# A change to a kernel

A Trainium2 kernel in raw Bass. Each change is traced through the code before it is run; then its result is given, and at the end why.

## The inputs

From the reference program:

~~~python
D_MODEL = 1024
BATCH = 1
SEQ = 1024
DEPTH = 1
DEC_BATCH = 1
DEC_SEQ = 64
PAST_LEN = 512
CHUNK = 64
D_A = 512
D_B = 512
CONV_A = 31
CONV_B = 3
D_FF = 2816
CONV_F = 3
D_IN = 2 * D_A + 3 * D_B + 2 * D_MODEL
RMS_EPS = 1e-6
LN_EPS = 1e-5
kernel_name = "gated_parallel_conv_streaming_encoder"
_drawn_inputs = setup_inputs
def setup_inputs(seed: int = 0) -> dict:
    key = jax.random.key(seed)
    ks = jax.random.split(key, 24)
    f32 = jnp.float32
    nrm = lambda k, shape, s: jax.random.normal(k, shape, f32) * s
    return {
        "x_prompt": nrm(ks[0], (BATCH, SEQ, D_MODEL), 1.0),
        "x_sample": nrm(ks[1], (DEC_BATCH, DEC_SEQ, D_MODEL), 1.0),
        "cache_conv_a": nrm(ks[2], (DEPTH, DEC_BATCH, CONV_A - 1, D_A), 0.5),
        "cache_conv_b": nrm(ks[3], (DEPTH, DEC_BATCH, CONV_B - 1, D_B), 0.5),
        "cache_ffn_conv": nrm(ks[4], (DEPTH, DEC_BATCH, CONV_F - 1, D_FF), 0.5),
        "norm1_g": 1.0 + nrm(ks[5], (DEPTH, D_MODEL), 0.02),
        "w_in": nrm(ks[6], (DEPTH, D_MODEL, D_IN), D_MODEL ** -0.5),
        "b_gate": nrm(ks[7], (DEPTH, 2 * D_MODEL), 0.02),
        "dw_a": nrm(ks[8], (DEPTH, CONV_A, D_A), CONV_A ** -0.5),
        "b_dw_a": nrm(ks[9], (DEPTH, D_A), 0.02),
        "ln_a_g": 1.0 + nrm(ks[10], (DEPTH, D_A), 0.02),
        "ln_a_b": nrm(ks[11], (DEPTH, D_A), 0.02),
        "w_a_out": nrm(ks[12], (DEPTH, D_A, D_MODEL), D_A ** -0.5),
        "dw_b": nrm(ks[13], (DEPTH, CONV_B, D_B), CONV_B ** -0.5),
        "w_b_out": nrm(ks[14], (DEPTH, D_B, D_MODEL), D_B ** -0.5),
        "w_o": nrm(ks[15], (DEPTH, D_MODEL, D_MODEL), D_MODEL ** -0.5),
        "norm2_g": 1.0 + nrm(ks[16], (DEPTH, D_MODEL), 0.02),
        "w_up": nrm(ks[17], (DEPTH, D_MODEL, 2 * D_FF), D_MODEL ** -0.5),
        "dw_f": nrm(ks[18], (DEPTH, CONV_F, D_FF), CONV_F ** -0.5),
        "w_down": nrm(ks[19], (DEPTH, D_FF, D_MODEL), D_FF ** -0.5),
        "final_g": 1.0 + nrm(ks[20], (D_MODEL,), 0.02),
    }
def setup_inputs(seed=0):
    import zlib
    import numpy as np
    out = dict(_drawn_inputs(seed))
    spreads = {}
    factors = {'b_gate': 8.0,
     'b_dw_a': 4.783,
     'ln_a_g': 7.39,
     'ln_a_b': 8.0,
     'norm2_g': 2.858,
     'final_g': 8.677,
     'cache_conv_b': 3.299}
    for name, (base, spread) in spreads.items():
        noise = np.random.default_rng([zlib.crc32(name.encode()), seed]).standard_normal(out[name].shape)
        drawn = base * np.exp(spread * noise) if base else spread * noise
        out[name] = __import__('jax').numpy.asarray(drawn.astype(out[name].dtype))
    for name, factor in factors.items():
        out[name] = (out[name] * factor).astype(out[name].dtype)
    return out
~~~

## The kernel

This version passes the check below. Parts that the changes do not touch are left out, as marked.

~~~python
from contextlib import ExitStack
import concourse.bass as bass
from concourse import mybir
F32 = mybir.dt.float32
F32R = mybir.dt.float32r
ALU = mybir.AluOpType
ACT = mybir.ActivationFunctionType
P = 128
CHUNKS = 3
def streaming_encoder(nc: bass.Bass, ins, outs):
    D = ins["x_prompt"].shape[2]
    NP = ins["x_prompt"].shape[1]
    NS = ins["x_sample"].shape[1]
    TAPS_A, DA = ins["dw_a"].shape[1:]
    TAPS_B, DB = ins["dw_b"].shape[1:]
    TAPS_F, DF = ins["dw_f"].shape[1:]
    RMS_EPS, LN_EPS = 1e-6, 1e-5
    KD, KA, KB, KF = D // P, DA // P, DB // P, DF // P
    HA, H = TAPS_A - 1, TAPS_B - 1
    assert TAPS_F == TAPS_B == 3 and KA == KB == 4 and KD == 8 and KF % 2 == 0
    P0 = 2 * H
    S0 = P0 + NP
    W = S0 + NS
    CW = W // CHUNKS
    assert CW * CHUNKS == W and CW % 2 == 0 and CW <= 512
    UW = 2 * HA + NP + NS
    CVW = UW - HA
    US = 2 * HA + NP
    CS = HA + NP
    TILES = [(0, r, P, P0 + r) for r in range(0, NP, P)] + [(1, 0, NS, S0)]
    NT = len(TILES)
    SW = NT * P
    T3 = NT // CHUNKS
# ... lines 34 to 39 stand in the diff
    N_P2 = N_P1 + 2 * KD
    N_WO = N_P2 + 2 * KD
    N_F = N_WO + KD
    G = KF // 2
    X_A, Y_A = 0, NT // 2
    X_B, Y_B = X_A + KA, Y_A + KA
    X_P1, Y_P1 = X_B + 3 * KB // 2, Y_B + 3 * KB // 2
    X_P2, Y_P2 = X_P1 + KD, Y_P1 + KD
    X_WO, Y_WO = X_P2 + KD, Y_P2 + KD
    X_F0, Y_F0 = X_WO + KD // 2, Y_WO + KD // 2
    X_F1, Y_F1 = X_F0 + 2, Y_F0 + 2
    X_DL = X_F1 + 2 * (G - 1)
    S_COLS = (NT + 1) // 2
    S_MEAN = S_COLS + 1
# ... lines 54 to 61 left out
    HN, MH, MW = (W - P0) // 2, KD // 2, KD // 2 * P
# ... lines 63 to 65 left out
    ND = len(DOWN)
# ... lines 67 to 80 left out
        pack_rows.append(sum(r for _, r in pack))
        assert pack_rows[-1] <= P and n % 2 == 0
        for name, rows in pack:
            C[name] = n
            n += rows
    NC = n
# ... lines 87 to 97 left out
    h_hi, h_at = place("h_hi", [P, KD, W], F32R)
    h_lo, _ = place("h_lo", [P, KD, W], F32R)
    cols, _ = place("cols", [P, NC], F32)
    ident, _ = place("ident", [P, P], F32)
    ones, _ = place("ones", [P, P], F32)
    state, _ = place("state", [P, 2 * H * (KB + KF) + 2 * HA * KA], F32)
    state_rows, _ = place("state_rows", [P, 4, P], F32)
    stats, _ = place("stats", [P, 64], F32)
    q_hi, q_at = place("q_hi", [P, KA, W], F32R)
    q_lo, _ = place("q_lo", [P, KA, W], F32R)
    mid, mid_at = place("mid", [P, KD * W], F32)
    res, _ = place("res", [P, KD * W], F32)
    w_raw, w_raw_at = place("w_raw", [P, 2, KD * P], F32)
    w_hi, _ = place("w_hi", [P, 2, KD * P], F32R)
    w_lo, w_lo_at = place("w_lo", [P, 2, KD * P], F32R)
    t0, _ = place("t0", [P, W], F32)
    t1, _ = place("t1", [P, W], F32)
    xr, _ = place("xr", [P, 3 * D], F32)
    U_AT = KD * W - KA * UW
    u_in = mid[:, U_AT:].rearrange("p (c n) -> p c n", c=KA)
    merged = mid[:, :].rearrange("p (c n) -> p c n", c=KD)
    XHAT = 4
    assert XHAT * D <= U_AT
    out_rows, _ = place("out_rows", [P, NT, D], F32, h_at)
    cv = res[:, 0:KA * CVW].rearrange("p (c n) -> p c n", c=KA)
    EA = KA * CVW
    EB = EA + CVW
    EC = EB + SW
# ... lines 126 to 132 stand in the diff
    diag = xr[:, SW:2 * SW]
    sq2 = xr[:, 0:SW]
    here = [q_at]
    def stack(name, shape, dtype, over=None):
        size = 4
        for n in shape[1:]:
            size *= n
        offset = here[0]
        if over is None:
            here[0] += -(-size // 32) * 32
            assert here[0] <= nc.sbuf_usable_end
        else:
            offset = over
        return nc.alloc_sbuf_tensor_at(name, shape, dtype, offset=offset), offset
    qk, qk_at = stack("qk", [P, 2, W], F32)
    qk_lo, _ = stack("qk_lo", [P, 2, W], F32R, qk_at)
    qt, qt_at = stack("qt", [P, 3, HN], F32)
    qt_lo, _ = stack("qt_lo", [P, 3, HN], F32R, qt_at)
    qb_hi, qb_at = stack("qb_hi", [P, 7, HN], F32R)
    sum7, _ = stack("sum7", [P, MH, HN], F32)
    wk, wk_at = stack("wk", [P, 4, MW], F32)
    wk_lo, _ = stack("wk_lo", [P, 4, MW], F32R, wk_at)
    ws, ws_at = stack("ws", [P, 3, MW], F32)
    ws_lo, _ = stack("ws_lo", [P, 3, MW], F32R, ws_at)
    wb_hi, wb_at = stack("wb_hi", [P, 7, MW], F32R)
    assert here[0] <= mid_at + 4 * KD * W
    wf_lo, _ = stack("wf_lo", [P, 2, KD * P], F32R, w_raw_at)
    here[0] = w_lo_at
    tf0, _ = stack("tf0", [P, W], F32)
    tf1, _ = stack("tf1", [P, W], F32)
    rb2_t, _ = stack("rb2", [P, W], F32)
    sum1, _ = stack("sum1", [P, MH, HN], F32)
    sum6, _ = stack("sum6", [P, MH, HN], F32)
    qf_hi, _ = stack("qf_hi", [P, 2, W], F32R, qk_at)
    qf_lo, _ = stack("qf_lo", [P, 2, W], F32R, qb_at)
    ac_t, _ = stack("ac", [P, W], F32, qt_at)
    wd_hi, _ = stack("wd_hi", [P, 2, D], F32R, wb_at)
    gf_t, _ = stack("gf_row", [P, D], F32, ws_at)
    sq_out, _ = stack("sq_out", [P, D], F32, h_at + 4 * NT * D)
    rb2, sl, ac, gf_row = rb2_t[:, :], tf1[:, :], ac_t[:, :], gf_t[:, :]
    wd_raw = wk[:, :, :].rearrange("p b c -> p (b c)")
    ss, ms, rs = stats[:, 0:NT], stats[:, NT:2 * NT], stats[:, 2 * NT:3 * NT]
    m9, r9 = stats[:, 3 * NT:4 * NT], stats[:, 4 * NT:5 * NT]
    half = stats[:, 5 * NT:6 * NT]
    ST_B = 2 * HA * KA
    ST_F = ST_B + 2 * H * KB
    def every(ap, first, count, step, k):
        return ap[:, first:first + count * step].rearrange("p (r c) -> p r c", c=step)[:, :, bass.ds(k, 1)]
    def col(name, k):
        return cols[:, bass.ds(C[name] + k, 1)]
    with ExitStack() as ctx:
        XYS = ctx.enter_context(nc.psum_tensor("XYS", [P, 2 * CHUNKS + 2, 512], F32))
        X, Y, S = XYS[:, 0:CHUNKS, :], XYS[:, CHUNKS:2 * CHUNKS, :], XYS[:, 2 * CHUNKS:, :]
        S_flat = S[:, :, :].rearrange("p b n -> p (b n)")
        def sem(name):
            return ctx.enter_context(nc.semaphore(name))
# ... lines 189 to 194 stand in the diff
        x_out, y_out, s_out = sem("x_out"), sem("y_out"), sem("s_out")
        unit_done, down_done, s_full, xt_done = sem("unit_done"), sem("down_done"), sem("s_full"), sem("xt_done")
        whi_done, wlo_done = sem("whi_done"), sem("wlo_done")
        wdhi_done, wdlo_done, ws_done = sem("wdhi_done"), sem("wdlo_done"), sem("ws_done")
        qt_done, qbhi_done, qblo_done = sem("qt_done"), sem("qbhi_done"), sem("qblo_done")
        sums_zero, down_added, block_done = sem("sums_zero"), sem("down_added"), sem("block_done")
        hhi_done, hlo_done = sem("hhi_done"), sem("hlo_done")
        qhi_done, qlo_done = sem("qhi_done"), sem("qlo_done")
        const_done, mean_done, rs_done, pads_done = sem("const_done"), sem("mean_done"), sem("rs_done"), sem("pads_done")
        warm = sem("warm")
        ss_done, sq_done, silu_done, state_done = sem("ss_done"), sem("sq_done"), sem("silu_done"), sem("state_done")
        xhat_done, hist_done, u_part, tap_done = sem("xhat_done"), sem("hist_done"), sem("u_part"), sem("tap_done")
        b_step, ln_step, prod_done, stat_step = sem("b_step"), sem("ln_step"), sem("prod_done"), sem("stat_step")
        f_step, y_done = sem("f_step"), sem("y_done")
        wo_part, added_part = sem("wo_part"), sem("added_part")
        value_part, ac_part, qhi_part, qlo_part = sem("value_part"), sem("ac_part"), sem("qhi_part"), sem("qlo_part")
        last_added = sem("last_added")
        def last_wo(c):
            return (wo_part, c + 1) if c < CHUNKS - 1 else (unit_done, N_F)
        def last_wo_added(c):
            return (added_part, c + 1) if c < CHUNKS - 1 else (y_out, Y_F0)
        LAST_BANKS = 4
        TURN_BEFORE = [(1, 1), (1, 3), (1, 7), (2, 1), (2, 4), (2, 6)]
        JOIN_AFTER = [(0, 2), (0, 5)]
        NORM_AFTER = [(1, 4), (1, 6), (2, 2), (2, 4)]
        def rows3(ap):
            return ap.rearrange("p (c n) -> p c n", c=CHUNKS)
        def bank(b):
            return b[:, :, 0:CW]
# ... lines 224 to 232 stand in the diff
        w_in_cols = ins["w_in"].rearrange("l (k p) c -> p (l k) c", p=P)
        w_a_cols = ins["w_a_out"].rearrange("l (k p) c -> p (l k) c", p=P)
        w_b_cols = ins["w_b_out"].rearrange("l (k p) c -> p (l k) c", p=P)
        w_o_cols = ins["w_o"].rearrange("l (k p) c -> p (l k) c", p=P)
        w_up_cols = ins["w_up"].rearrange("l (k p) c -> p (l k) c", p=P)
        w_down_rows = ins["w_down"].rearrange("l (g k p) c -> (l g) p k c", p=P, k=2)
        x_rows = [ins["x_prompt"].rearrange("b s d -> (b s) d"), ins["x_sample"].rearrange("b s d -> (b s) d")]
        y_rows = [outs["y_prompt"].rearrange("b s d -> (b s) d"), outs["y_sample"].rearrange("b s d -> (b s) d")]
        AG, AV = DA, 0
        BG, BC, BV = 2 * DA, 2 * DA + DB, 2 * DA + 2 * DB
        GA = 2 * DA + 3 * DB
        GB = GA + D
        block = ctx.enter_context(nc.Block())
        @block.sync
        def _(sp):
            def x_load(t):
                g, r, rows, _ = TILES[t]
                if t >= 3:
                    sp.wait_ge(xhat_done, t - 2)
                    sp.wait_ge(ss_done, t - 2)
                sp.dma_start(x_slot[t % 3][0:rows, :], x_rows[g][r:r + rows, :]).then_inc(x_in[t % 3], 16)
            def load(src, c, n0, per=0, i=0, first=False):
                s, k = n0 % 2, src.shape[1]
                if not first:
                    n = n0 + per * i
                    sp.wait_ge(wlo_done, n - 1)
# ... lines 259 to 265 stand in the diff
            x_load(3)
            load(w_in_cols, AV, 1, first=True)
            for t in range(4, NT):
                x_load(t)
            for k, pack in enumerate(PACKS):
                r = 0
                for name, rows in pack:
                    src = ins[name]
                    dims = " ".join("abcd"[:len(src.shape) - 1])
                    src = src.rearrange(f"{dims} (k p) -> ({dims} k) p", p=P)
                    sp.dma_start(packs[r:r + rows, k, :], src).then_inc(params_in, 16)
                    r += rows
            with sp.Fori(2, KA + 1) as j:
                load(w_in_cols, AG - P + P * j, N_A - 2, 2, j)
                load(w_in_cols, AV - P + P * j, N_A - 1, 2, j)
            with sp.Fori(0, KB // 2) as b:
# ... lines 282 to 285 left out
            for n0, gate, proj in ((N_P1, GB, w_b_cols), (N_P2, GA, w_a_cols)):
                with sp.Fori(1, KD // 2 + 1) as i:
# ... lines 288 to 294 left out
            def load_up(c, n0, i=0, in_place=True):
                s = n0 % 2
                if in_place:
                    sp.wait_ge(unit_done, n0 - 1 + 4 * i)
                else:
                    sp.wait_ge(wlo_done, n0 - 1)
# ... lines 301 to 309 left out
            sp.wait_ge(hlo_done, KD)
            load_down(0)
            load_up(DF + P, N_F + 3)
            with sp.Fori(1, G) as i:
# ... lines 314 to 316 left out
                sp.wait_ge(down_done, ND * i)
                load_down(i)
                load_up(DF + 2 * P * i + P, N_F + 3, i)
            sp.dma_start(gf_row, ins["final_g"].rearrange("(a d) -> a d", a=1).to_broadcast([P, D])).then_inc(gf_in, 16)
            n_out = 0
            sp.wait_ge(s_out, S_STATE + 1)
            for s, group in enumerate(("p", "s")):
                sp.dma_start(outs[f"new_conv_a_{group}"].rearrange("l b r (c p) -> (l b r c) p", p=P),
                             state_rows[0:HA * KA, s, :]).then_inc(stored, 16)
                sp.dma_start(outs[f"new_conv_b_{group}"].rearrange("l b r (c p) -> (l b r c) p", p=P),
                             state_rows[s * H * KB:(s + 1) * H * KB, 2, :]).then_inc(stored, 16)
            sp.wait_ge(s_out, S_FST + 1)
# ... lines 329 to 331 left out
            for t, (g, r, rows, _) in enumerate(TILES):
                sp.wait_ge(y_done, t + 1)
                sp.dma_start(y_rows[g][r:r + rows, :], out_rows[0:rows, t, :]).then_inc(stored, 16)
            sp.wait_ge(stored, 16 * (6 + NT))
        @block.gpsimd
        def _(pool):
            pool.memset(ident[:, :], 0.0).then_inc(const_done, 1)
            pool.wait_ge(const_done, 1)
            pool.affine_select(out=ident[:, :], in_=ident[:, :], compare_op=ALU.not_equal, fill=1.0, base=0,
                               pattern=[[-1, P]], channel_multiplier=1).then_inc(const_done, 1)
            pool.memset(half, -0.5).then_inc(const_done, 1)
            pool.memset(ones[:, :], 1.0).then_inc(const_done, 1)
            for part in (h_hi, h_lo):
                pool.memset(part[:, :, 0:P0].bitcast(F32), 0.0).then_inc(const_done, 1)
            for part in (q_hi, q_lo):
                pool.memset(part[:, :, 0:P0].bitcast(F32), 0.0).then_inc(const_done, 1)
            pool.memset(u_in[:, :, 0:HA - P0], 0.0).then_inc(const_done, 1)
            def rms_of_rows(t, rows, base):
                pool.wait_ge(ss_done, base + t + 1)
                pool.tensor_scalar(ms[0:rows, t:t + 1], ss[0:rows, t:t + 1], 1.0 / D, RMS_EPS,
                                   ALU.mult, ALU.add).then_inc(mean_done, 1)
                pool.wait_ge(mean_done, base + t + 1)
# ... lines 354 to 359 left out
            pool.wait_ge(s_out, S_VAR + 1)
            pool.tensor_tensor(r9, m9, half, ALU.pow).then_inc(rs_done, 1)
            pool.wait_ge(qlo_done, KB + 2 * KA)
            pool.memset(stream[:, :, 0:P0], 0.0).then_inc(pads_done, 1)
            pool.wait_ge(s_full, S_XT + NT - SKIP)
            pool.memset(sq2, 0.0).then_inc(stat_step, 1)
            pool.wait_ge(s_out, S_MS + 1)
# ... lines 367 to 369 left out
            pool.wait_ge(s_out, S_R2 + 2)
            for total in (sum1, sum6):
                pool.memset(total[:, :, :], 0.0).then_inc(sums_zero, 1)
            for t, (_, _, rows, _) in enumerate(TILES):
                pool.wait_ge(ss_done, NT + t + 1)
                pool.tensor_scalar(ms[0:rows, t:t + 1], ss[0:rows, t:t + 1], 1.0 / D, RMS_EPS,
                                   ALU.mult, ALU.add).then_inc(mean_done, 1)
# ... lines 377 to 380 left out
        def _(pe):
            def products(dst, w_at, a, cols, k, first, last):
                hi, lo = a
                for p, (w, act) in enumerate(((w_at[0], hi), (w_at[0], lo), (w_at[1], hi))):
                    done = pe.matmul(dst, w, act[:, k, cols[0]:cols[1]], start=(first and p == 0), stop=(last and p == 2))
                return done
            def unit_weights(slot, k, lo=w_lo):
                return w_hi[:, slot, k * P:(k + 1) * P], lo[:, slot, k * P:(k + 1) * P]
            def third(c):
                return (P0 if c == 0 else c * CW), (c + 1) * CW
            def chunk(b, c, slot, k_tiles, hi, lo, before=None, cuts=None, pads=False, w_low=w_lo):
                cols = third(c) if cuts is None else (cuts[c], cuts[c + 1])
                if pads:
                    cols = (c * CW, cols[1])
                start = cols[0] - (c * CW if cuts is None else cuts[c])
                for k in range(k_tiles):
                    if before:
                        before(k)
                    last = products(b[:, c, start:start + cols[1] - cols[0]], unit_weights(slot, k, w_low), (hi, lo),
                                    cols, k, k == 0, k == k_tiles - 1)
                return last
            def unit(n0, per, i, free, uses, k_tiles, hi, lo, hooks=(), before=None, part=None, cuts=None, w_low=w_lo,
                     order=range(CHUNKS)):
                slot = n0 % 2
                b = (X, Y)[slot]
                pe.wait_ge(wlo_done, n0 + 1 + per * i)
                pe.wait_ge(free, uses)
                for c in order:
                    last = chunk(b, c, slot, k_tiles, hi, lo, before and before(c), cuts, w_low=w_low)
                    if c == order[-1]:
                        last.then_inc(unit_done, 1)
                    elif part:
                        last.then_inc(part, 1)
                    if c < len(hooks) and hooks[c]:
                        hooks[c]()
            def turn_params():
                pe.wait_ge(params_in, 16 * sum(len(p) for p in PACKS))
                pe.wait_ge(s_out, S_COLS)
                for k, rows in enumerate(pack_rows):
                    last = pe.transpose(S[:, 0, pack_at[k]:pack_at[k] + rows], packs[0:rows, k, :],
                                        ident[0:rows, 0:rows])
                last.then_inc(s_full, 1)
# ... lines 423 to 433 stand in the diff
            def turned(t):
# ... lines 435 to 461 stand in the diff
                unit(N_A + 1, 2, j, y_out, Y_A + j, KD, h_hi, h_lo)
            with pe.Fori(0, KB // 2) as b:
                unit(N_B, 6, b, x_out, X_B + 3 * b, KD, h_hi, h_lo)
                unit(N_B + 1, 6, b, y_out, Y_B + 3 * b, KD, h_hi, h_lo)
                unit(N_B + 2, 6, b, x_out, X_B + 1 + 3 * b, KD, h_hi, h_lo)
                unit(N_B + 3, 6, b, y_out, Y_B + 1 + 3 * b, KD, h_hi, h_lo)
                unit(N_B + 4, 6, b, x_out, X_B + 2 + 3 * b, KD, h_hi, h_lo)
                unit(N_B + 5, 6, b, y_out, Y_B + 2 + 3 * b, KD, h_hi, h_lo)
            def row_of(src, part):
                def run():
                    if part == 0:
                        for c in range(2):
                            last = pe.matmul(S[:, c, :], ones[:, :], src[:, c * 512:(c + 1) * 512], start=True, stop=True)
                    else:
                        last = pe.matmul(S[:, 0, 0:SW - 1024], ones[:, :], src[:, 1024:SW], start=True, stop=True)
                    last.then_inc(s_full, 1)
                return run
            def mean_row(part):
                def run():
# ... lines 481 to 483 left out
                    pe.wait_ge(s_out, S_MEAN + part)
                    row_of(e_b, part)()
                return run
            def sum_columns(src):
                for t in range(NT):
                    last = pe.matmul(S[:, 0, t:t + 1], src[:, t * P:(t + 1) * P], ones[:, 0:1], start=True, stop=True)
                last.then_inc(s_full, 1)
            def ln_columns():
                pe.wait_ge(ln_step, 10)
                pe.wait_ge(s_out, S_VAR)
                sum_columns(e_b)
            def ln_row(part):
                def run():
                    if part == 0:
                        pe.wait_ge(ln_step, 11)
                    pe.wait_ge(s_out, S_LNR + part)
# ... lines 500 to 511 left out
            def turn_residual(t, use, loads, s):
                rows = TILES[t][2] if isinstance(t, int) else P
                pe.wait_ge(xr_in[s], 16 * loads)
                pe.wait_ge(s_out, use)
                for k in range(KD):
                    last = pe.transpose(S[:, k // 4, (k % 4) * P:(k % 4) * P + rows],
                                        xr[0:rows, s * D + k * P:s * D + (k + 1) * P], ident[0:rows, 0:rows])
                last.then_inc(s_full, 1)
# ... lines 520 to 524 left out
            pe.wait_ge(x_out, X_WO)
            for k in range(KD):
                pe.wait_ge(hlo_done, k + 1)
                for c in range(CHUNKS):
                    last = products(X[:, c, third(c)[0] - c * CW:CW], unit_weights(0, k), (h_hi, h_lo), third(c), k,
                                    k == 0, k == KD - 1)
            last.then_inc(unit_done, 1)
# ... lines 532 to 541 left out
            pe.wait_ge(s_out, S_STATE)
            for s in range(2):
                pe.transpose(S[0:HA * KA, 0, s * P:(s + 1) * P], state[:, s * HA * KA:(s + 1) * HA * KA], ident[:, :])
            pe.transpose(S[0:2 * H * KB, 0, 2 * P:3 * P], state[:, ST_B:ST_F], ident[:, :]).then_inc(s_full, 1)
            def ffn_in(c):
                return lambda k: pe.wait_ge(hlo_done, KD + KD * c + k + 1)
            def rms_columns():
                pe.wait_ge(stat_step, 1 + KD)
                pe.wait_ge(s_out, S_MS)
                sum_columns(sq2)
            def rms_row(part):
                def run():
                    if part == 0:
                        pe.wait_ge(stat_step, KD + 2)
                    pe.wait_ge(s_out, S_R2 + part)
# ... lines 557 to 568 left out
            def block_product(idx, m, j):
# ... lines 570 to 572 left out
                for c in range(2):
# ... lines 574 to 577 left out
                    last = pe.matmul(dst, w_low[:, w_k, rows], qb_hi[:, q_h, a:b], start=False, stop=True)
                last.then_inc(down_done, 1)
            def down(group, x_use, y_use):
# ... lines 581 to 583 left out
                pe.wait_ge(s_out, S_R2 + 2)
                for idx, (m, j) in enumerate(DOWN):
                    if idx == 2:
                        pe.wait_ge(x_out, x_use)
# ... lines 588 to 590 left out
            def ffn_units(i, **value_unit):
# ... lines 592 to 595 left out
                unit(N_F + 1, 4, i, y_out, yb, KD, h_hi, h_lo, w_low=wf_lo, order=(1, 2, 0),
                     before=lambda c: (lambda k: pe.wait_ge(down_added, ND * i)) if c == 0 else None)
# ... lines 598 to 603 left out
            pe.wait_ge(s_out, S_FST)
            pe.transpose(S[0:2 * H * KF, 0, 0:P], state[:, ST_F:], ident[:, :]).then_inc(s_full, 1)
            def turn_output(t):
                _, _, rows, c0 = TILES[t]
                b, first_bank = OUT_BANKS[t]
                if t == 0:
                    pe.wait_ge(s_out, S_END)
# ... lines 611 to 613 left out
                for k in range(KD):
# ... lines 615 to 618 left out
                    last = pe.transpose(b[0:rows, first_bank + k // 4, (k % 4) * P:(k % 4 + 1) * P],
                                        stream[:, k, c0:c0 + rows], ident[:, :])
                last.then_inc(xt_done, 1)
            pe.wait_ge(wdlo_done, 2 * (G - 1) + 1)
            pe.wait_ge(qlo_done, Q_F + 1)
            for c in range(CHUNKS):
                pe.wait_ge(qlo_part, c + 1)
                for m in range(KD):
# ... lines 627 to 631 left out
                    elif j < CHUNKS:
                        pe.wait_ge(x_out, X_DL)
                    for k in range(2):
                        last = products((X, Y)[j % LAST_BANKS // CHUNKS][:, j % LAST_BANKS % CHUNKS, 0:CUT_LEN[c]],
                                        down_weights(k, m), (qf_hi, qf_lo), (CUTS[c], CUTS[c + 1]), k, k == 0, k == 1)
                    last.then_inc(down_done, 1)
# ... lines 638 to 640 left out
        def _(act):
            act.wait_ge(const_done, 3)
            act.activation(state_rows[:, 0, 0:NT], half, ACT.Square).then_inc(warm, 1)
            def split_hi(n0, per=0, i=0, k_tiles=KD, first=False):
                s = n0 % 2
                act.wait_ge(w_in[s], 16 * (n0 // 2 + 1) + 16 * (per // 2) * i)
                if not first:
                    act.wait_ge(unit_done, n0 - 1 + per * i)
                act.activation(w_hi[:, s, 0:k_tiles * P], w_raw[:, s, 0:k_tiles * P], ACT.Copy).then_inc(whi_done, 1)
            def square_rows(t):
                rows = TILES[t][2]
                act.wait_ge(x_in[t % 3], 16 * (t // 3 + 1))
                if t:
                    act.wait_ge(ss_done, t)
                act.activation(t1[0:rows, 0:D], x_slot[t % 3][0:rows, :], ACT.Square,
                               accum_out=ss[0:rows, t:t + 1]).then_inc(ss_done, 1)
            def input_hi(t):
                _, _, rows, c0 = TILES[t]
                act.wait_ge(xt_done, t + 1)
                act.activation(h_hi[:, :, c0:c0 + rows], input_banks(t, rows), ACT.Copy).then_inc(hhi_done, 1)
# ... lines 661 to 685 stand in the diff
                split_hi(N_A + 3, 2, j)
            act.wait_ge(y_out, Y_A + KA)
            for s, c0 in enumerate((HA + NP - HA, UW - HA)):
                act.activation(state[:, s * HA * KA:(s + 1) * HA * KA].rearrange("p (r c) -> p c r", c=KA),
                               u_in[:, :, c0:c0 + HA], ACT.Copy).then_inc(state_done, 1)
            with act.Fori(0, KB // 2) as b:
                for u in range(2):
                    bk, out = ((X, x_out), (Y, y_out))[u]
                    nb = N_B + 3 * u
                    split_hi(nb + 2, 6, b)
                    act.wait_ge(*((x_out, X_B + 3 * b), (y_out, Y_B + 3 * b + 1))[u])
                    act.wait_ge(unit_done, nb + 1 + 6 * b)
                    act.activation(rows3(t0[:, :]), bank(bk), ACT.Copy).then_inc(out, 1)
                    split_hi(nb + 3, 6, b)
                    split_hi(nb + 4, 6, b, k_tiles=KD)
                    use = (X_B + 3 * b + 2, Y_B + 3 * b + 3)[u]
                    act.wait_ge((x_out, y_out)[u], use)
                    act.activation(q_hi[:, bass.ds(2 * b + u, 1), P0:W], t1[:, P0:W].rearrange("p (a n) -> p a n", a=1),
                                   ACT.Copy).then_inc(qhi_done, 1)
            def mix_gates(n0, gate, i, temps_free):
                for u in range(2):
                    split_hi(n0 + 2 + u, 4, i, k_tiles=KB)
# ... lines 708 to 713 left out
            def b_free(i):
                def run(u):
                    act.wait_ge((x_out, y_out)[u], (X_P1, Y_P1)[u] + 2 * i)
# ... lines 717 to 723 left out
            def copy_row(dst, n, part, scale=1.0, width=CVW):
                act.wait_ge(s_full, n + 1 + part - SKIP)
                lo, hi = (0, 1024) if part == 0 else (1024, width)
                act.activation(dst[:, lo:hi], S_flat[:, 0:hi - lo], ACT.Copy, scale=scale).then_inc(s_out, 1)
# ... lines 728 to 744 left out
            act.wait_ge(unit_done, N_P2)
# ... lines 746 to 749 left out
            for c in range(KA):
                act.wait_ge(silu_done, c + 1)
                for a, b, n in ((0, P0, NP), (CS, S0, NS)):
                    act.activation(q_hi[:, c, b:b + n], cv[:, c, a:a + n], ACT.Copy).then_inc(qhi_done, 1)
            def a_free(i):
                def run(u):
                    act.wait_ge(wlo_done, N_P2 + 3 + 4 * i)
                    act.wait_ge((x_out, y_out)[u], (X_P2, Y_P2)[u] + 2 * i)
                return run
            def load_x(t, s, turned_before):
                act.wait_ge(s_full, turned_before)
                act.dma_start(xr[:, s * D:(s + 1) * D], x_rows[0][bass.ds(t * P, P), :]).then_inc(xr_in[s], 16)
            def residual(t, c0, rows, use):
                act.wait_ge(s_full, use + 1 - SKIP)
                act.wait_ge(qlo_done, KB + 2 * KA)
                act.activation(stream[:, :, bass.ds(c0, rows)],
                               S[:, :, :].rearrange("p b (k n) -> p (b k) n", n=P)[:, :, 0:rows],
                               ACT.Copy).then_inc(s_out, 1)
            def merged_hi(k):
                act.wait_ge(prod_done, k + 1)
                act.activation(h_hi[:, k, :], merged[:, k, :], ACT.Copy).then_inc(hhi_done, 1)
# ... lines 771 to 786 left out
            act.dma_start(xr[0:NS, 0:D], x_rows[1][0:NS, :]).then_inc(xr_in[0], 16)
            residual(NT - 1, S0, NS, S_XT + NT - 1)
            def square_stream(i, u):
                act.wait_ge((x_out, y_out)[u], (X_WO, Y_WO)[u] + i + 1)
                act.activation((t0, t1)[u][:, :], res[:, bass.ds((2 * i + u) * W, W)], ACT.Square).then_inc(sq_done, 1)
# ... lines 792 to 797 left out
            for c in range(CHUNKS):
                act.wait_ge(*last_wo(c))
                for k in range(KD):
                    if k == KD - 1:
                        act.wait_ge(*last_wo_added(c))
                    act.activation(h_hi[:, k, c * CW:(c + 1) * CW], stream[:, k, c * CW:(c + 1) * CW], ACT.Copy,
                                   scale=col("norm2_g", k)).then_inc(hhi_done, 1)
# ... lines 805 to 807 left out
            act.activation(state_rows[0:HA * KA, 0:2, :].rearrange("p a n -> p (a n)"), S[0:HA * KA, 0, 0:2 * P],
                           ACT.Copy).then_inc(state_done, 1)
            act.activation(state_rows[0:2 * H * KB, 2, :], S[0:2 * H * KB, 0, 2 * P:3 * P], ACT.Copy).then_inc(s_out, 1)
# ... lines 811 to 813 left out
            def ffn_hi(use):
                act.wait_ge(y_out, use)
                act.activation(qf_hi[:, 0, :], ac, ACT.Copy).then_inc(qhi_done, 1)
            def split_down():
                act.wait_ge(wd_in, 16 * G)
                act.wait_ge(down_done, ND * (G - 1))
                act.activation(wd_hi[:, :, :].rearrange("p k c -> p (k c)"), wd_raw, ACT.Copy).then_inc(wdhi_done, 1)
            def down_blocks_hi(g):
                act.wait_ge(ws_done, 4 * g + 4)
                act.activation(wb_hi[:, 0:4, :], wk[:, :, :], ACT.Copy).then_inc(wdhi_done, 1)
                act.activation(wb_hi[:, 4:7, :], ws[:, :, :], ACT.Copy).then_inc(wdhi_done, 1)
            def value_hi(g, u, use):
                act.wait_ge(y_out, use)
                if u == 0:
                    act.activation(qb_hi[:, 0, :], qk[:, 0, P0:P0 + HN], ACT.Copy).then_inc(qbhi_done, 1)
                    act.wait_ge(qt_done, 4 * g + 1)
                    act.activation(qb_hi[:, 4, :], qt[:, 0, :], ACT.Copy).then_inc(qbhi_done, 1)
                else:
                    act.activation(qb_hi[:, 2:4, :].rearrange("p b n -> p (b n)"), qk[:, 1, P0:W],
                                   ACT.Copy).then_inc(qbhi_done, 1)
                    act.wait_ge(qt_done, 4 * g + 2)
                    act.activation(qb_hi[:, 1, :], qk[:, 0, P0 + HN:W], ACT.Copy).then_inc(qbhi_done, 1)
                    act.wait_ge(qt_done, 4 * g + 4)
                    act.activation(qb_hi[:, 5:7, :], qt[:, 1:3, :], ACT.Copy).then_inc(qbhi_done, 1)
# ... lines 838 to 867 left out
            for c in range(CHUNKS):
                act.wait_ge(ac_part, c + 1)
                act.activation(qf_hi[:, 1, CUTS[c]:CUTS[c + 1]], ac[:, CUTS[c]:CUTS[c + 1]], ACT.Copy).then_inc(qhi_part, 1)
            act.wait_ge(s_full, S_FST + 1 - SKIP)
            act.activation(state_rows[0:2 * H * KF, 3, :], S[0:2 * H * KF, 0, 0:P], ACT.Copy).then_inc(s_out, 1)
            for t, (_, _, rows, _) in enumerate(TILES):
                act.wait_ge(xt_done, NT + t + 1)
                act.wait_ge(ss_done, NT + t)
                act.activation(sq_out[0:rows, :], output_banks(t), ACT.Square,
                               accum_out=ss[0:rows, t:t + 1]).then_inc(ss_done, 1)
        @block.vector
        def _(dve):
            def sub(out, full, hi, done):
                dve.tensor_tensor(out, full, hi.bitcast(F32), ALU.subtract).then_inc(done, 1)
            def split_lo(n0, per=0, i=0, k_tiles=KD, lo=w_lo):
                s, n = n0 % 2, k_tiles * P
                dve.wait_ge(whi_done, n0 + 1 + per * i)
                sub(lo[:, s, 0:n], w_raw[:, s, 0:n], w_hi[:, s, 0:n], wlo_done)
            def normalise(t):
                rows = TILES[t][2]
                dve.wait_ge(rs_done, t + 1)
# ... lines 889 to 915 stand in the diff
                            cols[:, C["cache_conv_a"]:C["cache_conv_a"] + HA * KA].rearrange("p (r c) -> p c r", c=KA)
                            ).then_inc(hist_done, 1)
            dve.memset(res[:, EB:EB + P0], 0.0).then_inc(hist_done, 1)
            def first_tap(c):
                dve.wait_ge(hist_done, 2)
                dve.tensor_scalar(res[:, bass.ds(c * CVW, CVW)], mid[:, bass.ds(U_AT + c * UW, CVW)],
                                  col("dw_a", c), col("b_dw_a", c), ALU.mult, ALU.add).then_inc(tap_done, 1)
            def tap(c, k):
                dve.wait_ge(tap_done, c * TAPS_A + k)
                dst = res[:, bass.ds(c * CVW, CVW)]
                dve.scalar_tensor_tensor(dst, mid[:, bass.ds(U_AT + c * UW + k, CVW)], col("dw_a", k * KA + c), dst,
                                         ALU.mult, ALU.add).then_inc(tap_done, 1)
            def glu(j):
                dve.wait_ge(x_out, X_A + j + 1)
                dve.wait_ge(unit_done, N_A + 2 * j + 2)
                base = U_AT + j * UW + HA - P0
                cut = (CHUNKS - 1) * CW
                end = S0 - cut
                dve.tensor_tensor(mid[:, bass.ds(base, cut)].rearrange("p (c n) -> p c n", c=CHUNKS - 1),
                                  Y[:, 0:CHUNKS - 1, 0:CW],
                                  t0[:, 0:cut].rearrange("p (c n) -> p c n", c=CHUNKS - 1), ALU.mult).then_inc(u_part, 1)
                dve.tensor_tensor(mid[:, bass.ds(base + cut, end)], Y[:, CHUNKS - 1, 0:end], t0[:, cut:cut + end],
# ... lines 938 to 945 stand in the diff
            per = (TAPS_A - 1) // (KA - 1)
            with dve.Fori(1, KA) as j:
                for r in range(per // 2):
                    tap(0, 1 - per + r + per * j)
                split_lo(N_A + 2, 2, j)
                for r in range(per // 2, per):
                    tap(0, 1 - per + r + per * j)
                glu(j)
                split_lo(N_A + 3, 2, j)
            def mixer_b(b, u, taps):
                nb, c = N_B + 3 * u, 2 * b + u
                val, val_out, gate, gate_out = ((Y, y_out, X, x_out), (X, x_out, Y, y_out))[u]
                c_out, c_use = ((x_out, X_B + 3 * b + 1), (y_out, Y_B + 3 * b + 2))[u]
                v_use = (Y_B + 3 * b + 1, X_B + 3 * b + 3)[u]
                step = B_STEPS * u + 2 * B_STEPS * b
                split_lo(nb + 2, 6, b)
                taps(3 * u)
                dve.wait_ge(c_out, c_use)
                dve.wait_ge(unit_done, nb + 2 + 6 * b)
                dve.tensor_tensor(rows3(bw_in), bank(val), rows3(t0[:, :]), ALU.mult).then_inc(val_out, 1)
                split_lo(nb + 3, 6, b)
# ... lines 967 to 971 left out
                def conv(a, b, done):
                    out = v_row[:, a:b]
                    dve.tensor_scalar(out, bw_in[:, a - H:b - H], col("dw_b", c), None, ALU.mult).then_inc(b_step, 1)
                    for k in range(1, TAPS_B):
                        dve.wait_ge(b_step, done + k)
                        dve.scalar_tensor_tensor(out, bw_in[:, a - H + k:b - H + k], col("dw_b", k * KB + c), out,
                                                 ALU.mult, ALU.add).then_inc(b_step, 1)
                conv(P0, W, step + 1)
                dve.wait_ge(b_step, step + 1 + TAPS_B)
                dve.tensor_copy(bw_in[:, S0 - H:S0].rearrange("p (r a) -> p r a", a=1),
                                every(cols, C["cache_conv_b"], H, KB, c)).then_inc(b_step, 1)
# ... lines 983 to 987 left out
                dve.wait_ge(unit_done, nb + 3 + 6 * b)
                dve.tensor_tensor(rows3(t1[:, :]), bank(gate), rows3(v_row), ALU.mult).then_inc(gate_out, 1)
# ... lines 990 to 993 left out
            dve.wait_ge(y_out, Y_A + KA)
# ... lines 995 to 1002 left out
            def merge_b(u, i, n):
                bk, out = ((X, x_out), (Y, y_out))[u]
                dve.wait_ge(unit_done, n + 1)
                dve.wait_ge(out, (X_P1, Y_P1)[u] + 1 + 2 * i)
                dve.tensor_tensor(mid[:, bass.ds((2 * i + u) * W, W)].rearrange("p (c n) -> p c n", c=CHUNKS),
                                  bank(bk), rows3((t0, t1)[u][:, :]), ALU.mult).then_inc(out, 1)
# ... lines 1009 to 1025 left out
            dve.wait_ge(s_out, S_MEAN + 2)
# ... lines 1027 to 1035 left out
            def moments(use, n, eps):
                dve.wait_ge(s_full, use + 1 - SKIP)
                dve.tensor_scalar(m9, S[:, 0, 0:NT], 1.0 / n, eps, ALU.mult, ALU.add).then_inc(s_out, 1)
            def diagonals(done, count):
                dve.wait_ge(rs_done, count)
                dve.tensor_tensor(diag.rearrange("p (t n) -> p t n", t=NT),
                                  ident[:, :].rearrange("p (a n) -> p a n", a=1).to_broadcast([P, NT, P]),
                                  r9.rearrange("p (t a) -> p t a", a=1).to_broadcast([P, NT, P]),
                                  ALU.mult).then_inc(done, 1)
# ... lines 1045 to 1050 left out
            dve.wait_ge(s_out, S_LNR + 2)
            for c in range(KA):
                dve.tensor_tensor(cv[:, c, :], cv[:, c, :], e_c[:, 0:CVW], ALU.mult).then_inc(ln_step, 1)
# ... lines 1054 to 1290 left out
_INS = ["x_prompt", "x_sample", "cache_conv_a", "cache_conv_b", "cache_ffn_conv", "norm1_g", "w_in", "b_gate",
# ... lines 1292 to 1295 left out
def kernel(**inputs):
# ... lines 1297 to 1306 left out
        depth, batch, rows, width = inputs[f"cache_{name}"].shape
        shapes[f"new_{name}_p"] = (depth, inputs["x_prompt"].shape[0], rows, width)
        shapes[f"new_{name}_s"] = (depth, batch, rows, width)
    ins = {n: nc.dram_tensor(f"in_{n}", arrays[f"in_{n}"].shape, F32, kind="ExternalInput").ap() for n in _INS}
# ... lines 1311 to 1314 left out
~~~

## The check

Each version is built for the chip and then run in the instruction-level simulator with its race detector on. The run must end, and the outputs must be finite and agree with the reference within bounds. A version can fail by a data race, a semaphore race, a deadlock, NaN or inf, wrong values, a read of memory that it has not written, or a refusal by the build. The simulator fills memory that was never written with NaN and refuses most reads of bytes that still belong to an earlier tile.

## Change 1, to the kernel above

~~~diff
--- before.py
+++ after.py
@@ -34,6 +34,9 @@
     CUTS = [P0] + [P0 + T3 * P * c for c in range(1, CHUNKS)] + [W]
     CUT_LEN = [b - a for a, b in zip(CUTS, CUTS[1:])]
     assert T3 * CHUNKS == NT and 256 <= min(CUT_LEN) and max(CUT_LEN) <= 512
+    FIRST = [0, P0 + 2 * P, P0 + 5 * P, W]
+    FIRST_NEED = [1, 4, 8]
+    assert NT == 9 and W - FIRST[2] <= 512
     N_A = 0
     N_B = N_A + 2 * KA
     N_P1 = N_B + 3 * KB
@@ -126,7 +129,7 @@
     bw_in, v_row, e_b, e_c = res[:, EA:EA + W], res[:, EB:EB + W], res[:, EB:EB + SW], res[:, EC:EC + SW]
     assert EC + SW <= KD * W and SW >= CVW
     packs = res[:, 0:4 * P].rearrange("p (k n) -> p k n", k=4)
-    g1_row = res[:, EB:EB + D]
+    g1_row, g1_one = res[:, EB:EB + D], res[0:1, EB + D:EB + 2 * D]
     stream = res[:, :].rearrange("p (c n) -> p c n", c=KD)
     x_slot = [xr[:, s * D:(s + 1) * D] for s in range(3)]
     sq = [xr[:, 0:CVW], xr[:, SW:SW + CVW]]
@@ -189,6 +192,7 @@
         x_in = [sem(f"x_in{s}") for s in range(3)]
         xr_in = [sem(f"xr_in{s}") for s in range(2)]
         params_in, g1_in, gf_in = sem("params_in"), sem("g1_in"), sem("gf_in")
+        g1_full, g1_done = sem("g1_full"), sem("g1_done")
         w_in = [sem("w_in0"), sem("w_in1")]
         wd_in = sem("wd_in")
         stored = sem("stored")
@@ -224,9 +228,16 @@
         B_STEPS = 8
         F_STEPS = 9
         OUT_BANKS = [((S, 0), (Y, 1))[t % 2] for t in range(NT - T3)] + [(X, 0), (S, 0), (Y, 1)]
+        TURN_IN = [2 * CHUNKS, CHUNKS - 1]
+        FIRST_BANK = [(0, 0), (1, 0), (2, 0)], [(1, 0), (2, 0), (0, 512 - W + FIRST[2])]
+        assert FIRST_BANK[1][2][1] >= P0
+        def first_bank(n, c, a, b):
+            bank_, at_ = FIRST_BANK[n][c]
+            return (X, Y)[n][:, bank_, at_ + a - FIRST[c]:at_ + b - FIRST[c]]
         def input_banks(t, rows):
-            b = Y[:, 1:3, :] if t % 2 else S[:, :, :]
+            b = XYS[:, TURN_IN[t % 2]:TURN_IN[t % 2] + 2, :]
             return b.rearrange("p b (k n) -> p (b k) n", n=P)[:, :, 0:rows]
+        g1_bank = Y[:, 1:3, :].rearrange("p b n -> p (b n)")
         def output_banks(t):
             b, first_bank = OUT_BANKS[t]
             return b[0:TILES[t][2], first_bank:first_bank + 2, :].rearrange("p b n -> p (b n)")
@@ -259,7 +270,7 @@
                 sp.dma_start(w_raw[:, s, 0:k * P].rearrange("p (k c) -> p k c", k=k),
                              src[:, :, bass.ds(c, P)]).then_inc(w_in[s], 16)
             x_load(0)
-            sp.dma_start(g1_row, ins["norm1_g"][0:1, :].to_broadcast([P, D])).then_inc(g1_in, 16)
+            sp.dma_start(g1_one, ins["norm1_g"][0:1, :]).then_inc(g1_in, 16)
             x_load(1)
             x_load(2)
             load(w_in_cols, AG, 0, first=True)
@@ -423,11 +434,10 @@
             def turn_input(t):
                 rows = TILES[t][2]
                 pe.wait_ge(xhat_done, t + 1)
-                b, first_bank, free = (Y, 1, y_out) if t % 2 else (S, 0, s_out)
                 if t >= 2:
-                    pe.wait_ge(free, t // 2)
+                    pe.wait_ge((s_out, y_out)[t % 2], t // 2)
                 for k in range(KD):
-                    last = pe.transpose(b[:, first_bank + k // 4, (k % 4) * P:(k % 4) * P + rows],
+                    last = pe.transpose(XYS[:, TURN_IN[t % 2] + k // 4, (k % 4) * P:(k % 4) * P + rows],
                                         mid[0:rows, (t % XHAT) * D + k * P:(t % XHAT) * D + (k + 1) * P],
                                         ident[0:rows, 0:rows])
                 last.then_inc(xt_done, 1)
@@ -435,27 +445,42 @@
                 pe.wait_ge(s_out, 1 + t // 2)
                 if t:
                     pe.wait_ge(y_out, (t + 1) // 2)
-            need = [max(t for t, tile in enumerate(TILES) if tile[3] < (c + 1) * CW) for c in range(CHUNKS)]
-            turns = {(0, 0, 4): [3], (1, 0, 0): [4], (1, 0, 4): [5], (0, 1, 0): [6], (0, 1, 2): [7], (0, 1, 6): [8]}
-            assert need == [2, 5, 8] and NT == 9
+            turns = {(0, 0, 6): [2], (1, 0, 3): [3], (1, 0, 6): [4], (0, 1, 0): [5], (0, 1, 5): [6], (1, 1, 0): [7],
+                     (1, 1, 4): [8]}
             def piece(n, c):
                 def before(k):
                     if k == 0:
-                        turned(need[c])
+                        turned(FIRST_NEED[c])
                     for t in turns.get((n, c, k), ()):
                         turn_input(t)
-                return chunk((X, Y)[n], c, n, KD, h_hi, h_lo, before, pads=True)
+                cols = FIRST[c], FIRST[c + 1]
+                for k in range(KD):
+                    before(k)
+                    last = products(first_bank(n, c, *cols), unit_weights(n, k), (h_hi, h_lo), cols, k, k == 0, k == KD - 1)
+                return last
+            def fill(count):
+                for _ in range(count):
+                    pe.transpose(S[:, 0, 0:P], ident[:, :], ident[:, :])
+            pe.wait_ge(const_done, 4)
+            fill(6)
+            pe.wait_ge(g1_in, 16)
+            for c in range(2):
+                last = pe.matmul(Y[:, 1 + c, :], ones[0:1, :], g1_one[:, c * 512:(c + 1) * 512], start=True, stop=True)
+            last.then_inc(g1_full, 1)
+            fill(8)
+            turn_input(0)
+            turn_input(1)
             pe.wait_ge(const_done, 9)
-            for t in range(need[0] + 1):
-                turn_input(t)
             pe.wait_ge(wlo_done, 1)
             piece(0, 0)
+            pe.wait_ge(g1_done, 1)
             pe.wait_ge(wlo_done, 2)
             piece(1, 0)
             piece(0, 1)
+            piece(1, 1)
             piece(0, 2).then_inc(unit_done, 1)
             turn_params()
-            piece(1, 1)
+            pe.matmul(Y[:, 0, 0:P0], w_hi[:, 1, 0:P], h_hi[:, 0, 0:P0], start=True, stop=True)
             piece(1, 2).then_inc(unit_done, 1)
             with pe.Fori(1, KA) as j:
                 unit(N_A, 2, j, x_out, X_A + j, KD, h_hi, h_lo)
@@ -661,25 +686,30 @@
             square_rows(0)
             square_rows(1)
             input_hi(0)
-            square_rows(2)
             split_hi(0, first=True)
             input_hi(1)
+            square_rows(2)
+            act.wait_ge(xhat_done, 2)
+            act.activation(g1_row, g1_bank, ACT.Copy).then_inc(g1_done, 1)
             square_rows(3)
-            input_hi(2)
-            square_rows(4)
             split_hi(1, first=True)
-            square_rows(5)
-            input_hi(3)
-            for t in range(4, NT):
+            for t in range(2, NT):
+                input_hi(t)
                 if t + 2 < NT:
                     square_rows(t + 2)
-                input_hi(t)
             act.wait_ge(s_full, 1)
             act.activation(cols[:, :], S[:, 0, 0:NC], ACT.Copy).then_inc(s_out, 1)
             def sigmoid(b, dst, bias, n, out):
                 act.wait_ge(unit_done, n + 1)
                 act.activation(rows3(dst), bank(b), ACT.Sigmoid, bias=bias).then_inc(out, 1)
-            with act.Fori(0, KA) as j:
+            split_hi(N_A + 2)
+            act.wait_ge(y_out, Y_A)
+            act.wait_ge(unit_done, N_A + 1)
+            for a, b, c in zip(FIRST, FIRST[1:], range(CHUNKS)):
+                gated = act.activation(t0[:, a:b], first_bank(0, c, a, b), ACT.Sigmoid)
+            gated.then_inc(x_out, 1)
+            split_hi(N_A + 3)
+            with act.Fori(1, KA) as j:
                 split_hi(N_A + 2, 2, j)
                 act.wait_ge(y_out, Y_A + j)
                 sigmoid(X, t0[:, :], 0.0, N_A + 2 * j, x_out)
@@ -889,27 +919,25 @@
                 if t >= XHAT:
                     dve.wait_ge(xt_done, t - XHAT + 1)
                 dve.scalar_tensor_tensor(mid[0:rows, (t % XHAT) * D:(t % XHAT + 1) * D], x_slot[t % 3][0:rows, :],
-                                         rs[0:rows, t:t + 1], g1_row[0:rows, :], ALU.mult,
+                                         rs[0:rows, t:t + 1], (g1_bank if t < 2 else g1_row)[0:rows, :], ALU.mult,
                                          ALU.mult).then_inc(xhat_done, 1)
             def input_lo(t):
                 _, _, rows, c0 = TILES[t]
                 dve.wait_ge(hhi_done, t + 1)
                 sub(h_lo[:, :, c0:c0 + rows], input_banks(t, rows), h_hi[:, :, c0:c0 + rows], y_out if t % 2 else s_out)
-            dve.wait_ge(g1_in, 16)
+            dve.wait_ge(g1_full, 1)
             normalise(0)
             normalise(1)
             input_lo(0)
+            split_lo(0)
+            input_lo(1)
+            dve.wait_ge(g1_done, 1)
             normalise(2)
-            input_lo(1)
-            split_lo(0)
-            input_lo(2)
-            normalise(3)
-            normalise(4)
             split_lo(1)
             for t in range(3, NT):
-                input_lo(t)
-                if t + 2 < NT:
-                    normalise(t + 2)
+                normalise(t)
+                input_lo(t - 1)
+            input_lo(NT - 1)
             dve.wait_ge(const_done, 9)
             dve.wait_ge(s_out, S_COLS + 1)
             dve.tensor_copy(u_in[:, :, US - HA:US],
@@ -938,8 +966,17 @@
                                   ALU.mult).then_inc(u_part, 1)
                 dve.tensor_tensor(mid[:, bass.ds(U_AT + j * UW + US, NS)], Y[:, CHUNKS - 1, CW - NS:CW], t0[:, S0:W],
                                   ALU.mult).then_inc(y_out, 1)
+            def first_glu():
+                dve.wait_ge(x_out, X_A + 1)
+                dve.wait_ge(unit_done, N_A + 2)
+                base = U_AT + HA - P0
+                for a, b, c in zip(FIRST, FIRST[1:], range(CHUNKS)):
+                    b = min(b, S0)
+                    dve.tensor_tensor(mid[:, base + a:base + b], first_bank(1, c, a, b), t0[:, a:b], ALU.mult).then_inc(u_part, 1)
+                dve.tensor_tensor(mid[:, U_AT + US:U_AT + US + NS], first_bank(1, CHUNKS - 1, S0, W),
+                                  t0[:, S0:W], ALU.mult).then_inc(y_out, 1)
             split_lo(N_A + 2)
-            glu(0)
+            first_glu()
             split_lo(N_A + 3)
             dve.wait_ge(y_out, Y_A + 1)
             first_tap(0)
~~~

### Trace

1. Hunks in order.
   - FIRST, FIRST_NEED and asserts are new, so the first two units cut the columns unevenly.
   - `g1_one` is one row in `res`. Semaphores `g1_full` and `g1_done` are new.
   - `TURN_IN`, `FIRST_BANK`, `first_bank` and `g1_bank` assign PSUM banks.
   - The SP DMA now fetches one row of norm1_g.
   - `turn_input` uses XYS banks 6,7 or 2,3.
   - PE gets new turns, `piece`, `fill`, the g1 matmuls, a new piece order and a pad matmul.
   - ACT gets a new startup order, a g1 copy and a peeled first gate.
   - DVE gets a new startup order and `first_glu`.

2. Constants. P0=4, S0=1028, W=1092, CW=364, NT=9, so FIRST=[0,260,644,1092] with lengths 260, 384 and 448. Tiles start at 4+128t: tile 1 ends at 260, tile 4 at 644, tile 8 at 1092. FIRST_NEED [1,4,8] therefore covers each cut. FIRST_BANK[1][2] starts at 512-1092+644=64, so that piece fills Y bank 0, 64:512. Every piece stays inside one bank and both asserts hold.

3. SBUF for gamma. EA=4472, EB=5590, KD*W=8736. `g1_one` ends at 5590+2048=7638, in range. It lies past `g1_row` (EB to EB+1024) and away from `packs` (0:512). PE reads it after `g1_in` 16. A later DVE writer such as `v_row` follows DVE's own wait on `g1_full`. No overlap is left open.

4. The g1 matmuls: `ones[0:1, :]` by 512 fp32 columns fills Y banks 1 and 2 on 128 partitions, one bank each. `ones` is the fourth const_done increment and PE waits for 4. DVE's `scalar_tensor_tensor` has x_slot in SBUF and only `g1_bank` in PSUM. The Trainium skill's PSUM page allows one PSUM tensor input on VectorE, so the operands are legal.

5. Who touches Y banks 1 and 2 next? ACT waits `xhat_done` 2, which follows both DVE reads, copies to `g1_row` and raises `g1_done`. PE waits `g1_done` before piece(1,0) on Y1 and piece(1,1) on Y2. DVE waits it before normalise(2). Meanwhile turn 0 uses S and turn 1 uses X2 and Y0. No bank is shared by two engines at once.

6. PE startup. `fill` writes S bank 0 from `ident`, with only PE there before turn 0, in PE order. Piece(0,0) writes X0 with tiles 0,1 turned (s_out 1, y_out 1). Turn 2 at k=6 needs xhat 3 and s_out 1. Piece(1,0) on Y1 holds turn 3 (xhat 4, y_out 1, banks X2,Y0) and turn 4 (s_out 2). Piece(0,1) on X1 needs s_out 3 and y_out 2, then turn 5 (y_out 2) and turn 6 (s_out 3). Piece(1,1) on Y2 holds turn 7 (y_out 3) and turn 8 (s_out 4). Piece(0,2) takes X2 only after s_out 5 and y_out 4, when every odd tile has been drained. Piece(1,2) takes Y0 after the same point.

7. Can the three engines lock?
   - Start: DVE runs norm 0, norm 1, lo 0, split 0, lo 1, norm 2, split_lo(1). ACT runs squares 0,1, hi 0, split 0, hi 1, square 2, g1 copy, square 3, split 1. SP's load(AV) sits behind x_load(3), which needs only xhat 1 and ss 1. All are reachable.
   - Middle, t=5: norm 5 needs square 5, which follows hi 3. Hi 3 needs turn 3, which needs xhat 4. Lo 4 needs hi 4 and turn 4, whose s_out 2 comes from lo 2.
   - t=6: norm 6 needs square 6 after hi 4. Lo 5 needs turn 5, with s_out 3 from lo 4 and xhat 6 from norm 6's predecessor.
   - Last: norm 8 needs square 8 after hi 6. Lo 7 needs turn 7, with y_out 3 from lo 5. Lo 8 needs turn 8, with s_out 4 from lo 6.
   
   The chain advances to the end.

8. Reuse of the `mid` slots: norm t waits xt_done t-3, meaning the transpose of t-4 is done. Turns are issued 0 to 8 in order, so counts match tiles. `x_load` keeps its xhat and ss waits.

9. Pads. X0 columns 0:4 are written by piece(0,0), whose columns begin at 0. Later units write from column 4 while `bank(Y)` reads from 0. Y0 columns 0:4 held turn 7 data. The new matmul of `w_hi[:, 1, 0:P]` with `h_hi[:, 0, 0:P0]` overwrites them with products of zero pads, after y_out 4. Piece(1,2) then opens a group in the same bank at 64. Per the Trainium skill's PSUM page, its start clears bits, not data, so the zeros stay. `w_hi` slot 1 is refilled only at split_hi(3), which waits unit_done 2, after this matmul.

10. Peeled gate. `split_hi(N_A+2)` with i=0 waits w_in[0] 32 and unit_done 1, as the loop's trip 0 did. The sigmoid waits y_out 4 and reads X0[0:260], X1[0:384], X2[0:448]. Only the last activation increments `x_out`. Is t0[:, 0:644] covered for DVE? The tensor engine page gives ScalarE a strict FIFO, and `glu` likewise publishes three DVE writes to the first tap through one wait on `y_out`. That supports the order, though ACT's writes here are the first printed ones without an increment of their own. x_out becomes 1, which is what PE's unit j=1 waits.

11. `first_glu`. base=U_AT+26. Pieces 0:260, 260:644 and 644:1028 read Y1, Y2 and Y0[64:448], ending at u column 1054, where the copied sample history begins. The sample part reads Y0[448:512] with t0[1028:1092] into u columns 1084:1148. Pad columns 26:30 get 0 times 0.5. y_out becomes 5, matching PE's free wait for j=1 and `Y_A + 1`.

12. u_part. `glu` raises it twice, `first_glu` three times, so the total is 9 instead of 8. Does a wait count it? No printed wait names it; the lines from 995 to 1002 and after 1054 are left out. The printed consumer `first_tap` uses y_out. Nothing printed fails here.

13. Other totals: s_out reaches 5 before turn_params and 6 after the cols copy, agreeing with S_COLS. unit_done is 1 after piece(0,2) and 2 after piece(1,2). wlo_done and whi_done keep their order 0,1,2,3.

14. Weighing: no printed line gives a fault. The riskiest new access is odd-tile traffic in X2 and Y0 beside the first products, closed by `turned(FIRST_NEED[c])` before the pieces on those banks. The remaining doubts are the two sigmoid writes without an increment and the unseen use of `u_part`. The forecast is that it should pass.

Verdict before the run: it passes the check (chance of passing: 76 in 100).

### Result

The version passed the check. It also gave the right result on a Trainium2 chip.

## Why change 1 passed

A near version failed with a data race:

~~~text
PsumBankConflict: PSUM bank conflict (core 0): DVE READ(XYS) and the earlier Activation READ(XYS) both use PSUM bank 0, partitions 0-31, and nothing orders them: the earlier instruction is Activation instruction #4 and engine DVE is only synchronized with Activation instructions through #2.
Prior Instruction I-4470 : ACT Activation wait:S[g1_full]>=1 out=[dt.float32@res_60_set+5590:[[8736, 128], [1, 1024]]] in=[dt.float32@XYS_set:[[4096, 128], [1, 1024]], 0, 1, 0] func=ActivationFunctionType.Copy  update:S[g1_done]++1
[cut]
~~~

From that version to this one (the hunks that bear on the fault; 7 others are left out):

~~~diff
--- before.py
+++ after.py
@@ -451,5 +454,9 @@
                     for t in turns.get((n, c, k), ()):
                         turn_input(t)
-                return chunk((X, Y)[n], c, n, KD, h_hi, h_lo, before, cuts=FIRST)
+                cols = FIRST[c], FIRST[c + 1]
+                for k in range(KD):
+                    before(k)
+                    last = products(first_bank(n, c, *cols), unit_weights(n, k), (h_hi, h_lo), cols, k, k == 0, k == KD - 1)
+                return last
             def fill(count):
                 for _ in range(count):
@@ -474,4 +481,5 @@
             piece(0, 2).then_inc(unit_done, 1)
             turn_params()
+            pe.matmul(Y[:, 0, 0:P0], w_hi[:, 1, 0:P], h_hi[:, 0, 0:P0], start=True, stop=True)
             piece(1, 2).then_inc(unit_done, 1)
             with pe.Fori(1, KA) as j:
@@ -675,13 +683,13 @@
                 _, _, rows, c0 = TILES[t]
                 act.wait_ge(xt_done, t + 1)
-                act.activation(input_columns(h_hi, c0, rows), input_banks(t, rows), ACT.Copy).then_inc(hhi_done, 1)
+                act.activation(h_hi[:, :, c0:c0 + rows], input_banks(t, rows), ACT.Copy).then_inc(hhi_done, 1)
             square_rows(0)
             square_rows(1)
-            act.wait_ge(g1_full, 1)
-            act.activation(g1_row, g1_bank, ACT.Copy).then_inc(g1_done, 1)
             input_hi(0)
             split_hi(0, first=True)
             input_hi(1)
             square_rows(2)
+            act.wait_ge(xhat_done, 2)
+            act.activation(g1_row, g1_bank, ACT.Copy).then_inc(g1_done, 1)
             square_rows(3)
             split_hi(1, first=True)
@@ -699,5 +707,5 @@
             act.wait_ge(unit_done, N_A + 1)
             for a, b, c in zip(FIRST, FIRST[1:], range(CHUNKS)):
-                gated = act.activation(t0[:, a:b], X[:, c, 0:b - a], ACT.Sigmoid)
+                gated = act.activation(t0[:, a:b], first_bank(0, c, a, b), ACT.Sigmoid)
             gated.then_inc(x_out, 1)
             split_hi(N_A + 3)
~~~

The easiest place to break is the hand-over of the gamma banks. DVE reads `g1_bank` in `normalise(0)` and `normalise(1)`, and ACT copies the same banks, Y1 and Y2, into `g1_row`. The copy stands behind `input_hi(1)`, whose `xt_done` 2 follows PE's own wait for `xhat_done` 2, and behind `act.wait_ge(xhat_done, 2)`, which states the same order: it starts only when both DVE reads have completed. DVE then touches S, X2 and Y0 in its next steps, and takes `g1_row` only after `g1_done`.

The near version had the bank in X[:, 0:2]. It issued the copy after `act.wait_ge(g1_full, 1)`, the same event that releases DVE. Its message shows that: ACT waits `S[g1_full]>=1`, reads `XYS`, writes `res` at 5590 (EB) and raises `g1_done`, while a DVE read of bank 0 knows ACT only through #2. The copy is #4, after the warm-up and two squares, so the DVE side is likely `normalise(0)`.

The deciding rule is in the message and on the PSUM page: two engines may not use one bank × quadrant at once, reads against reads included.

PE's overwrites of Y1 and Y2 wait behind `pe.wait_ge(g1_done, 1)`. The pad matmul into `Y[:, 0, 0:P0]` keeps columns 0 to 3 zero for later units.

The trace in hindsight. The forecast was right. Step 5 decided it: it names the `xhat_done` 2 wait that the near version lacked and the `g1_done` waits that guard reuse. 

Recounted: lengths 260, 384 and 448; `s_out` 5 and `y_out` 4 before `piece(0, 2)`; u columns ending at 1054; `u_part` 9 against 8.

Step 14 ranked the odd-tile banks as riskiest, while the near version broke at the gamma copy. Step 12 rested on left-out lines; the result settles that the ninth `u_part` increment harms no wait. Step 10's doubt, one increment for three sigmoid writes, is settled for this simulator run. The chip run was right too, but does not prove the order.

To carry over. When a value staged in PSUM is read directly by one engine and also copied out by another, check that the two reads are ordered with each other, beyond both waiting for the producer.
